# A change to a kernel

A Trainium2 kernel in Tile. Each change is traced through the code before it is run; then its result is given, and at the end why.

## The inputs

From the reference program:

~~~python
D_MODEL = 1024
BATCH = 1
SEQ = 512
DEPTH = 2
CTX_LEN = 256
GRID_W = 64
HEAD_DIM = 64
N_MIXERS = 4
GROUP_W = D_MODEL // N_MIXERS
MIX_HEADS = GROUP_W // HEAD_DIM
D_MIX = N_MIXERS * GROUP_W
D_FF = 2816
N_MOD = 9
ROPE_THETA = 10000.0
EPS = 1e-6
NEG_INF = -1e30
SWA_KV_HEADS = MIX_HEADS // 2
SWA_WINDOW = 128
SWA_BLOCK = 128
DN_CONV = 3
DN_CHUNK = 64
MLA_Q_RANK = D_MODEL // 4
MLA_KV_RANK = D_MODEL // 8
MLA_NOPE = 64
MLA_ROPE = 32
MLA_V = 64
MLA_BLOCK = 128
NA_KR = 8
NA_KC = 16
NA_QC = 16
NA_KSPAN = 2 * NA_QC
IN_SIZES = (GROUP_W, SWA_KV_HEADS * HEAD_DIM, SWA_KV_HEADS * HEAD_DIM,
            3 * GROUP_W, GROUP_W, 2 * MIX_HEADS, 2 * MIX_HEADS,
            MLA_Q_RANK, MLA_KV_RANK, MLA_ROPE,
            GROUP_W, GROUP_W, GROUP_W)
IN_PROJ = sum(IN_SIZES)
kernel_name = 'hybrid_parallel_heads_dit_block'
F32 = jnp.float32
_drawn_inputs = setup_inputs
def setup_inputs(seed: int = 0) -> dict:
    key = jax.random.key(seed)
    ks = iter(jax.random.split(key, 32))
    L, D = DEPTH, D_MODEL
    def nrm(shape, std):
        return std * jax.random.normal(next(ks), shape, F32)
    def gain(shape):
        return 1.0 + nrm(shape, 0.02)
    dt = jnp.exp(jax.random.uniform(next(ks), (L, 2, MIX_HEADS), F32, float(np.log(1e-3)), float(np.log(1e-1))))
    return {
        'x': nrm((BATCH, SEQ, D), 1.0),
        'c': nrm((BATCH, D), 1.0),
        'ctx': nrm((BATCH, CTX_LEN, D), 1.0),
        'c_ctx': nrm((D,), 1.0),
        'ada_w': nrm((L, D, N_MOD * D), 0.5 * D ** -0.5),
        'ada_b': nrm((L, N_MOD * D), 0.01),
        'norm1_g': gain((L, D)),
        'ffn1_wg': nrm((L, D, D_FF), D ** -0.5),
        'ffn1_wu': nrm((L, D, D_FF), D ** -0.5),
        'ffn1_wd': nrm((L, D_FF, D), D_FF ** -0.5),
        'norm2_g': gain((L, D)),
        'w_in': nrm((L, D, IN_PROJ), D ** -0.5),
        'swa_sink': nrm((L, MIX_HEADS), 0.5),
        'dn_conv_w': nrm((L, DN_CONV, 3 * GROUP_W), DN_CONV ** -0.5),
        'dn_a_log': jnp.log(jax.random.uniform(next(ks), (L, 2, MIX_HEADS), F32, 1.0, 16.0)),
        'dn_dt_bias': dt + jnp.log(-jnp.expm1(-dt)),
        'dn_norm_g': gain((L, HEAD_DIM)),
        'mla_q_norm_g': gain((L, MLA_Q_RANK)),
        'mla_w_uq': nrm((L, MLA_Q_RANK, MIX_HEADS * (MLA_NOPE + MLA_ROPE)), MLA_Q_RANK ** -0.5),
        'mla_kv_norm_g': gain((L, MLA_KV_RANK)),
        'mla_w_ukv': nrm((L, MLA_KV_RANK, MIX_HEADS * (MLA_NOPE + MLA_V)), MLA_KV_RANK ** -0.5),
        'na_rpb': nrm((L, MIX_HEADS, 2 * NA_KR - 1, 2 * NA_KC - 1), 0.1),
        'w_out': nrm((L, D_MIX, D), D_MIX ** -0.5),
        'norm3_g': gain((L, D)),
        'ffn2_wg': nrm((L, D, D_FF), D ** -0.5),
        'ffn2_wu': nrm((L, D, D_FF), D ** -0.5),
        'ffn2_wd': nrm((L, D_FF, D), D_FF ** -0.5),
        'final_norm_g': gain((D,)),
    }
def setup_inputs(seed=0):
    import zlib
    import numpy as np
    out = dict(_drawn_inputs(seed))
    spreads = {}
    factors = {'ada_b': 4.887,
     'norm1_g': 8.0,
     'norm2_g': 8.0,
     'swa_sink': 8.0,
     'dn_a_log': 3.386,
     'dn_norm_g': 8.0,
     'mla_q_norm_g': 8.0,
     'mla_w_uq': 2.77,
     'mla_kv_norm_g': 8.0,
     'na_rpb': 34.866,
     'norm3_g': 8.0,
     'final_norm_g': 9.828}
    for name, (base, spread) in spreads.items():
        noise = np.random.default_rng([zlib.crc32(name.encode()), seed]).standard_normal(out[name].shape)
        drawn = base * np.exp(spread * noise) if base else spread * noise
        out[name] = jnp.asarray(drawn.astype(out[name].dtype))
    for name, factor in factors.items():
        out[name] = (out[name] * factor).astype(out[name].dtype)
    return out
~~~

## The kernel

This version passes the check below. Parts that the changes do not touch are left out, as marked.

~~~python
# ... lines 1 to 4 stand in the diff
F32 = mybir.dt.float32
F32R = mybir.dt.float32r
BF16 = mybir.dt.bfloat16
ACTF = mybir.ActivationFunctionType
ALU = mybir.AluOpType
AX = mybir.AxisListType
PSUM = bass.MemoryType.PSUM
D = 1024
KD = 8
TX = 512
TC = 256
FF = 2816
NF = 22
GROUPS = [(0, 6), (6, 12), (12, 17), (17, 22)]
# ... lines 19 to 31 stand in the diff
        self.st = st
        self.ss = {}
        self.rings = ALLB
        self.wn, self.wsets = 0, None
        self.auxr, self.auxn = "r", 0
        self.side_x, self.side_o = "left", "right"
        e = st.enter_context
        self.const = e(tc.tile_pool(name="const", bufs=1))
        self.sm = e(tc.tile_pool(name="sm", bufs=2))
        self.ps = e(tc.tile_pool(name="ps", bufs=1, space=PSUM))
        self.bank = 0
        nc = self.nc
        self.ident = self.const.tile([128, 128], F32, name="ident")
        nc.sync.dma_start(out=self.ident, in_=I["ident"])
        self.ones = self.const.tile([128, 128], F32, name="ones")
        nc.vector.memset(self.ones, 1.0)
        self.mhalf = self.const.tile([128, 1], F32, name="mhalf")
        nc.vector.memset(self.mhalf, -0.5)
        self.gains = self.const.tile([128, 7, KD], F32, name="gains")
        nc.sync.dma_start(out=self.gains, in_=I["gains"])
        self.T = {"A": TX, "C": TC}
        self.mods = [self.const.tile([128, 72, 2], F32, name="mod%d" % l) for l in range(2)]
        self.modAs = [self.const.tile([128, 3, KD, 2], F32, name="modA%d" % l) for l in range(2)]
        self.modGs = [self.const.tile([128, 3, KD, 2], F32, name="modG%d" % l) for l in range(2)]
    def set_layer(self, l):
        self.mod, self.modA, self.modG = self.mods[l], self.modAs[l], self.modGs[l]
    def open_xn(self):
# ... lines 59 to 80 stand in the diff
            tags = tags if left else tags[1:] + tags[:1]
        else:
            tags = tags if left else tags[3:] + tags[:3]
        for t in tags:
            pool.tile([128, w], F32 if t[1] == "r" else F32R, tag=t, name=t)
    def psum(self, shape=(128, 512), name="pt", ring=None):
        if ring is None:
            ring = self.rings[self.bank % len(self.rings)]
            self.bank += 1
        return self.ps.tile(list(shape), F32, tag=ring, name=name, bufs=BANKS[ring])
# ... lines 91 to 93 left out
    def load_x(self):
        for p, src in (("A", "xT"), ("C", "cxT")):
            for k in range(0, KD, 4):
                self.nc.sync.dma_start(out=self.X[p][:, k:k + 4], in_=self.I[src][:, k:k + 4])
    def ada_prep(self):
        nc = self.nc
        raw = self.const.tile([128, KD, 2], F32, name="craw")
        nc.sync.dma_start(out=raw, in_=self.I["cT"])
        self.silc = self.const.tile([128, KD, 32], F32, name="silc")
        nc.vector.memset(self.silc, 0.0)
# ... lines 104 to 117 stand in the diff
            tp = self.ada_rows(acc)
            src = tp.rearrange("p s (g r) -> p g s r", r=32)[:, :, :, 0:2]
# ... lines 120 to 155 stand in the diff
    def ada_bias(self, l, c, src, ng):
        b = self.adab[:, l, c:c + 4 * ng].rearrange("p (g s o) -> p g s o", s=4, o=1).to_broadcast([128, ng, 4, 2])
        dst = self.mods[l][:, c:c + 4 * ng].rearrange("p (g s) r -> p g s r", s=4)
        self.nc.vector.tensor_tensor(dst, src, b, op=ALU.add)
    def mod_cols(self, l, j):
        nc = self.nc
        i = j // 3
        src = self.mods[l][:, j * 8:(j + 1) * 8]
        if j % 3 == 1:
            g = self.gains[:, 3 * l + i].rearrange("p (k o) -> p k o", o=1).to_broadcast([128, KD, 2])
            nc.vector.scalar_tensor_tensor(out=self.modAs[l][:, i], in0=src, scalar=1.0, in1=g, op0=ALU.add, op1=ALU.mult)
        elif j % 3 == 2:
            nc.vector.tensor_scalar(out=self.modGs[l][:, i], in0=src, scalar1=1.0 if i == 1 else 0.5, scalar2=None, op0=ALU.mult)
    def fill(self, n):
        for _ in range(n):
            if next(self.side, self) is self:
                return
    def unit(self, u):
        o, t = UNITS[u]
        return u[0], slice(o, o + t), t
    def units(self, parts, split=True):
        return [u for p in reversed(parts) for u in (("A0", "A1") if p == "A" and split else (p,))]
    def sumsq(self, u, m):
        nc = self.nc
        p, c, t = self.unit(u)
        if m == 0 and c.start == 0:
            self.ss[p] = self.fs.tile([128, self.T[p]], F32, tag="ss" + p, name="ss" + p, bufs=1)
        ss = self.ss[p][:, c]
# ... lines 184 to 190 stand in the diff
        nc = self.nc
        s = self.psum((128, nb), name="nsum", ring=ring)
        for b in range(nb):
            nc.tensor.matmul(s[:, b:b + 1], lhsT=ss[:, b * 128:(b + 1) * 128], rhs=self.ones[:, 0:1])
        r = self.rsqrt(s, [128, nb], dim)
        dg = self.sm.tile([128, nb, 128], F32, tag="dg%d" % nb, name="dg", bufs=1)
# ... lines 197 to 199 left out
        rb = self.psum((128, nb * 128), name="rb", ring=ring)
        nc.tensor.matmul(rb, lhsT=self.ones, rhs=dg.rearrange("p b c -> p (b c)"))
        return rb
    def rsqrt(self, src, shape, dim):
        nc = self.nc
        n = shape[1]
        v = self.sm.tile(shape, F32, tag="rsq_v%d" % n, name="rsv")
        nc.vector.tensor_scalar(out=v, in0=src, scalar1=1.0 / dim, scalar2=EPS, op0=ALU.mult, op1=ALU.add)
        r = self.sm.tile(shape, F32, tag="rsq_r%d" % n, name="rsr")
        nc.gpsimd.tensor_tensor(r, v, self.mhalf.to_broadcast(shape), op=ALU.pow)
        return r
    def norm(self, u, i):
        nc = self.nc
        p, c, t = self.unit(u)
# ... lines 214 to 223 stand in the diff
        nc = self.nc
        if eng == "A":
            nc.scalar.copy(hi, src)
        elif eng == "V":
            nc.vector.tensor_copy(hi, src)
        else:
# ... lines 230 to 235 stand in the diff
        self.nc.sync.dma_start(out=raw[:, :w], in_=ap)
        hi = self.wp.tile([128, self.ww], F32R, tag="wh" + n, name="wh")
# ... lines 238 to 310 stand in the diff
        rb = self.rstd_bc(self.ss["A"][:, c], t // 128, D, NR)
        for k in range(KD):
            x = self.X["A"][:, k, c]
            nc.vector.scalar_tensor_tensor(out=x, in0=x, scalar=self.gains[:, 6, k:k + 1], in1=rb,
                                           op0=ALU.mult, op1=ALU.mult)
            if k % 2:
                nc.sync.dma_start(out=self.O["out"][k - 1:k + 1, :, c].rearrange("k p t -> p k t"), in_=self.X["A"][:, k - 1:k + 1, c])
def pack(inp):
    import numpy as np
    a = {k: np.asarray(v) for k, v in inp.items()}
    L = 2
    c = np.ascontiguousarray
    col = lambda v: v.reshape(v.shape[:-1] + (-1, 128))
# ... lines 324 to 332 left out
    up = np.stack([np.stack([a[f"ffn{i}_wg"], a[f"ffn{i}_wu"]], 1) for i in (1, 2)], 1)
    r["wgu"] = c(up.reshape(L, 2, 2, KD, 128, NF, 128).transpose(0, 1, 5, 4, 2, 3, 6)).reshape(L, 2, NF, 128, 2, 1024)
    dn = np.stack([a["ffn1_wd"], a["ffn2_wd"]], 1)
# ... lines 336 to 339 left out
class Mix:
    def t3(self, name, shape=(128, 768), dt=F32):
# ... lines 342 to 346 left out
    def mix_consts(self):
        nc = self.nc
        I = self.I
# ... lines 350 to 353 left out
        nc.sync.dma_start(out=self.sink, in_=I["sink"])
# ... lines 355 to 362 left out
        self.mlag = self.const.tile([128, 2, 3], F32, name="mlag")
        nc.sync.dma_start(out=self.mlag, in_=I["mlag"])
    def proj(self, l, ch, parts, M=128, perm=False, halves=False):
        wh, wl = self.weight(self.I["win"][l, ch], 1024)
# ... lines 367 to 381 stand in the diff
        for p, t in ps.items():
            o = 0 if p == "A" else TX
            self.nc.scalar.copy(dst[:, o:o + self.T[p]], t[:dst.shape[0]])
    def store(self, l, ch, parts, perm=False, fn=ACTF.Copy):
        u = self.t3("ev")
        for p, ps in self.proj(l, ch, parts, 128, perm).items():
            o = 0 if p == "A" else TX
            self.nc.scalar.activation(u[:, o:o + self.T[p]], ps, fn)
        w = 768 if len(parts) == 2 else TX
        self.nc.sync.dma_start(out=self.ud[ch, :, 0:w], in_=u[:, 0:w])
    def keep(self, ch, rows, w, src):
        nc = self.nc
        r = slice(*rows)
        hi, lo = self.t3("eh", dt=F32R), self.t3("el", dt=F32R)
# ... lines 396 to 411 left out
    def store_pair(self, l, ch, parts, perm=False, rope=False):
        nc = self.nc
        ps = self.proj(l, ch, parts, 128, perm)
        src = {0 if p == "A" else TX: t for p, t in ps.items()}
# ... lines 416 to 426 left out
    def mla_up(self, l, need):
        nc = self.nc
        ud = self.ud
        both = ["A", "C"]
# ... lines 431 to 433 left out
        def normed(chs, parts, dim, gi):
            ww = 768 if "C" in parts else TX
            us = []
# ... lines 437 to 444 left out
            for u in us[1:]:
                sq = self.t3("lsq")
# ... lines 447 to 470 left out
        for g in range(4):
            wh, wl = self.weight(self.I["wukv"][l, :, g * 128:(g + 1) * 128], 128)
            src = {}
# ... lines 474 to 586 left out
    def scores(self, hd, kb):
        nc = self.nc
        tp = self.tp
# ... lines 590 to 601 left out
        if kb is None:
            st = self.psum((128, 2, TC), name="stc")
            for j in range(2):
                mm(st[:, j], 4 + j, TX, 768, True)
            src, n, q0 = st.rearrange("p a c -> p (a c)"), 512, 0
        else:
# ... lines 608 to 610 left out
            st = self.psum((128, n), name="st")
            mm(st, kb, q0 * 128, q1 * 128, not local)
            src = st
            if local:
# ... lines 615 to 618 left out
                if bias is not None:
                    src = tp.tile([128, 512], F32, tag="sb", name="sb", bufs=2)[:, :n]
# ... lines 621 to 667 left out
    def attentions(self, l, need):
        nc = self.nc
        tp = self.tp
# ... lines 671 to 721 left out
        H = [load(0), load(1)]
        for _ in self.row_max(H[0]):
# ... lines 724 to 728 left out
        side = []
# ... lines 730 to 756 left out
def mix_pack(inp, r):
    import numpy as np
    a = {k: np.asarray(v) for k, v in inp.items()}
    L = 2
# ... lines 761 to 765 left out
    chunks = [np.concatenate([w[:, :, 1536:1552], z(16), kr, kr[:, :, sw], z(32)], 2)]
# ... lines 767 to 811 left out
    S = np.zeros((L, 128, 4, 384), np.float32)
    T = np.zeros((L, 128, 4, 384), np.float32)
# ... lines 814 to 830 left out
class DN:
    def dn_const(self, pool, keep):
        nc = self.nc
        I = self.I
# ... lines 835 to 843 left out
    def dn_tokens(self, l, need, dp, dt):
# ... lines 845 to 847 left out
        tok = [dp.tile([128, 6, 256], F32, name=n) for n in ("Kt", "Qt", "Vt")]
        for i in range(6):
            parts = ["A", "C"] if need or i not in (2, 3) else ["A"]
# ... lines 851 to 871 left out
    def dn_gates(self, l, ab, gp, dt):
# ... lines 873 to 875 left out
        S = [128, 6, 8]
# ... lines 877 to 882 left out
        nc.scalar.activation(e, a, ACTF.Exp, scale=-1.0)
# ... lines 884 to 920 left out
    def dn_prep(self, l, need, tok, ab, late, dp, dt):
# ... lines 922 to 946 left out
        for j, T in enumerate((K, Q)):
            n = 6 if j == 0 else nm
            v = dt.tile([128, 24], F32, tag="kv", name="kv")
            for m in range(0, n, 2):
                sq = dt.tile([128, 8, 64], F32, tag="tg", name="sqk", bufs=2)
# ... lines 952 to 978 left out
        def invert(d):
# ... lines 980 to 996 left out
            M = big[:, 0:1024].rearrange("p (i j) -> p i j", i=32)
            nc.vector.transpose(M if d == 0 else M.rearrange("p j c -> p c j"), DC.rearrange("p u c -> p c u"))
            T = big[:, 1024:2048].rearrange("p (i j) -> p i j", i=32)
            nc.vector.memset(T, 0.0)
            nc.vector.memset(T.rearrange("p i j -> p (i j)")[:, 0:1024:33], 1.0)
            for i in range(31):
                yield
                R, C = 31 - i, i + 1
# ... lines 1005 to 1017 left out
    def dn_chain(self, l, need, tok, prep, pc):
        nc = self.nc
        ident = self.ident
        ps = lambda shape, name: self.psum(shape, name, ring="d")
        nm = 6 if need else 4
        K, Q, V = tok
        beta, eg, egn, IB, Tc, A21 = prep
# ... lines 1025 to 1033 left out
        order = [(4, 5, 0, 1, 2, 3), (5, 4, 3, 2, 1, 0)]
        state = [None, None]
        done = {}
        def chain(d):
            for mi in range(6):
# ... lines 1039 to 1087 left out
                B = pc.tile([128, 2, 2, 64], F32, tag="bt", name="B")
                nc.scalar.copy(B, mb[:, 1])
                if outp:
# ... lines 1091 to 1102 left out
                    P = pc.tile([128, 4, 64], F32, tag="P", name="P")
# ... lines 1104 to 1113 left out
                for n in ((0, 1), (1, 0))[d]:
                    S = state[d]
# ... lines 1116 to 1118 left out
                    S1 = pc.tile([128, 2, 64], F32, tag="S%d" % d, name="S", bufs=3)
# ... lines 1120 to 1152 left out
    def dn_out(self, m, Oa, ng, pc):
# ... lines 1154 to 1157 left out
        sq = pc.tile([128, 4, 64], F32, tag="P", name="osq")
# ... lines 1159 to 1170 left out
def dn_pack(inp, r):
    import numpy as np
    a = {k: np.asarray(v) for k, v in inp.items()}
    L = 2
# ... lines 1175 to 1189 left out
    r["dnng"] = c(np.tile(a["dn_norm_g"], (1, 2)).T)
    return r
class Kern(Net, Mix, DN):
    def run(self):
        tc, nc = self.tc, self.nc
        self.xd = {q: tc.dram_tile([128, KD, t], F32, name="xd" + q) for q, t in self.T.items()}
        self.yd = [tc.dram_tile([128, 768], F32, name="yd%d" % k) for k in range(KD)]
        self.ud = tc.dram_tile([UR, 128, 768], F32, name="ud")
        ch = [10, 11, 12, 14, 15, 16, 17] + list(range(UQ, UK))
        self.hl = {c: tc.dram_tile([2, 192 if c < UQ else 96, 768], F32, name="hl%d" % c) for c in ch}
        self.mk = tc.dram_tile([2, 4, 96, 768], F32, name="mk")
# ... lines 1201 to 1224 stand in the diff
                        self.norm(u, 0)
                    self.second_half(0, both, then)
# ... lines 1227 to 1237 stand in the diff
        nc = self.nc
# ... lines 1239 to 1254 stand in the diff
            x = self.X[p][:, m, c]
            nc.vector.scalar_tensor_tensor(out=x, in0=acc, scalar=self.modG[:, 1, m, r:r + 1], in1=x,
                                           op0=ALU.mult, op1=ALU.add)
            self.sumsq(u, m)
        n1 = NK[l]
        banks = {(p, m): self.psum((128, self.T[p]), "wo", ring) for (p, m), ring in
                 zip([(p, m) for p in parts for m in range(n1)], "ddrrpp")}
        ks = (2, 3, 0, 1, 6, 7, 4, 5)
        for i, k in enumerate(ks):
            wh, wl = self.weight(self.I["woutk%d" % l][k], n1 * 128)
            take(k)
            for p in reversed(parts):
# ... lines 1267 to 1276 left out
        def rest(u, m, wh, wl):
            acc = self.psum((128, self.unit(u)[2]), name="wo")
            for i, k in enumerate(ks):
                c = slice(k * 128, k * 128 + 128)
                mm(acc, u, k, wh[:, c], wl[:, c], i == 0, i == KD - 1)
            close(acc, u, m)
        for m in range(n1, KD - 2):
            w = load(m)
            for p in reversed(parts):
                rest(p, m, *w)
        w = [load(m) for m in (KD - 2, KD - 1)]
        due = None
        for u in self.units(parts):
            for j in range(2):
                rest(u, KD - 2 + j, *w[j])
                if due and j == 0:
# ... lines 1293 to 1299 stand in the diff
        qp = both if need else ["A"]
        sx, so = self.side_x, self.side_o
        pool = lambda st, n, b, side: st.enter_context(tc.tile_pool(name=n, bufs=b, side=side, reuse_waits="tile"))
        part = lambda ch: qp if ch in (10, 11, 14, 15, 20, 21) else both
        def store(ch):
            if ch in self.hl:
                self.store_pair(l, ch, part(ch), perm=ch >= 14, rope=ch < 13)
            else:
                self.store(l, ch, part(ch), perm=14 <= ch < 20, fn=ACTF.Silu if ch >= 20 else ACTF.Copy)
        self.rings = "pr"
        with ExitStack() as keep:
# ... lines 1311 to 1314 left out
            with ExitStack() as sx_st:
# ... lines 1316 to 1320 left out
                with ExitStack() as st:
# ... lines 1322 to 1326 left out
                    ab = dt.tile([128, 6, 16], F32, name="ab")
# ... lines 1328 to 1331 left out
                    tok = self.dn_tokens(l, need, dp, dt)
                    prep, steps = self.dn_prep(l, need, tok, ab, late, dp, dt)
                    todo = [20, 21, 13, 12, 10, 11, 18, 16, 14, 19, 17, 15]
                    def fill(n):
                        for _ in range(n):
                            next(steps, None)
# ... lines 1338 to 1351 left out
                pc = pool(keep, "pc", 2, so)
            self.close_xn()
            self.rings = "p"
            with ExitStack() as st:
# ... lines 1356 to 1359 left out
                nc.gpsimd.dma_start(out=self.masks, in_=self.I["masks"])
                chain = self.dn_chain(l, need, tok, prep, pc)
                att = self.attentions(l, need)
                n = 0.0
                for _ in chain:
                    n += STEPS
                    while n >= 1:
                        n -= 1
                        next(att, None)
                self.auxr = "rd"
                for _ in att:
                    pass
                self.auxr = "r"
# ... lines 1373 to 1379 stand in the diff
def trace(tc, I, O):
    with ExitStack() as st:
        Kern(tc, I, O, st).run()
def pack_all(inputs):
    import numpy as np
# ... lines 1385 to 1391 left out
    return {k: np.ascontiguousarray(r[k]) for k in _INS}
def kernel(**inputs):
    import numpy as np
# ... lines 1395 to 1401 stand in the diff
        trace(tc, I, O)
    r = run_bass_kernel_spmd(nc, [arrays], core_ids=[0])
    out = np.asarray(r.results[0]["out"]).reshape(D, TX)
    return np.ascontiguousarray(out.T).reshape(1, TX, D)
~~~

## The check

Each version is built for the chip and then run in the instruction-level simulator with its race detector on. The run must end, and the outputs must be finite and agree with the reference within bounds. A version can fail by a data race, a semaphore race, a deadlock, NaN or inf, wrong values, a read of memory that it has not written, or a refusal by the build. The simulator fills memory that was never written with NaN and refuses most reads of bytes that still belong to an earlier tile. Tile gives a tile its slot at its first write; tiles of one tag take their slots in the order in which the code first writes them, while other ready work may be reordered; a deadlock over slots is found when the kernel is built.

## Change 1, to the kernel above

~~~diff
--- before.py
+++ after.py
@@ -1,4 +1,5 @@
 from contextlib import ExitStack
+from itertools import chain
 import concourse.bass as bass
 import concourse.tile as tile
 from concourse import mybir
@@ -19,13 +20,23 @@
 EPS = 1e-6
 WB, AB = 6, 5
 AL = 3
-NS, LAG = [0, 2, 2, 2], 2
+LAG = 2
 NR = "r"
 SSV, SSM = ("A1",), 5
+RB, BB, WAIT = 4, 5, 3
 PASSES = {1: [["A0"], ["A1"]], 2: [["C"], ["A0"], ["A1"]]}
+GROUPS2 = [(f, f + 3) for f in range(0, 18, 3)] + [(18, 22)]
+SLOTS = 7
 UNITS = {"A": (0, 512), "A0": (0, 256), "A1": (256, 256), "C": (0, 256)}
 BANKS = {"p": 4, "r": 2, "d": 2}
 ALLB = "ppd"
+class Cols:
+    def __init__(self, tiles):
+        self.tiles = tiles
+    def __getitem__(self, ix):
+        c = ix[1]
+        i = c.start // 512
+        return self.tiles[i][:, c.start - 512 * i:c.stop - 512 * i]
 class Net:
     def __init__(self, tc, I, O, st):
         self.tc, self.nc, self.I, self.O = tc, tc.nc, I, O
@@ -59,22 +70,32 @@
         self.side_x, self.side_o = self.side_o, self.side_x
         self.xnp = self.tc.tile_pool(name="xn", bufs=1, side=self.side_x, reuse_waits="tile")
         p = self.xnp.__enter__()
-        self.XNh, self.XNl = {}, {}
-        for q, t in self.T.items():
-            self.XNh[q] = p.tile([128, KD, t], F32R, name="xnh" + q)
-            self.XNl[q] = p.tile([128, KD, t], F32R, name="xnl" + q)
+        self.XN = {w: [p.tile([128, 4, 2, 384], F32R, name="xn%s%d" % (w, i)) for i in range(2)] for w in "hl"}
+    def xn(self, w, u, k):
+        return self.tok(self.XN[w][k // 4][:, k % 4], u)
+    def tok(self, t, u):
+        return {"A": t[:, :, 0:256], "C": t[:, :, 256:384], "A0": t[:, 0, 0:256], "A1": t[:, 1, 0:256]}[u]
+    def two(self, t, u):
+        return t.rearrange("p (h t) -> p h t", h=2) if len(u) == 1 else t
     def close_xn(self):
         self.xnp.__exit__(None, None, None)
-    def ffn_pools(self, st):
+    def ffn_pools(self, st, both):
         e = lambda n, b, s: st.enter_context(self.tc.tile_pool(name=n, bufs=b, side=s, reuse_waits="tile"))
-        self.weights(e("wp", 3, self.side_x), 1024)
-        self.fs = e("fs", 2, self.side_x)
+        if not both:
+            self.weights(e("wp", 3, self.side_x), 1024)
+            self.fs = e("fs", 2, self.side_x)
+        else:
+            self.wp, self.wblk = e("wp", 1, self.side_x), True
+            self.raws = 0
+            self.fs = e("fs", 2, self.side_x)
         p = e("xp", 1, self.side_o)
         self.X = {q: p.tile([128, KD, t], F32, name="x" + q) for q, t in self.T.items()}
-        self.hp = e("hp", 8, self.side_o)
+        self.hp = e("hp", 4 if both else 8, self.side_o)
+        if both:
+            self.tp7 = e("t7", 1, self.side_o)
         self.wa = e("wa", WB, self.side_o)
     def weights(self, pool, w, sets=None):
-        self.wp, self.ww, self.wsets, self.wn = pool, w, sets, -1
+        self.wp, self.ww, self.wsets, self.wn, self.wblk = pool, w, sets, -1, False
         tags = ["wr", "wh", "wl"] if sets is None else ["w%s%d" % (t, n) for n in range(sets) for t in "rhl"]
         left = self.side_x == "left"
         if sets is None:
@@ -104,14 +125,17 @@
         nc.scalar.activation(self.silc[:, :, 0:2], raw, ACTF.Silu)
         self.adab = self.const.tile([128, 2, 72], F32, name="adab")
         nc.sync.dma_start(out=self.adab, in_=self.I["adab"])
-    def ada(self, l):
+    def ada(self, l, j0, j1):
         nc = self.nc
         load = lambda q, t, k, c: q.dma_start(out=t, in_=self.I["ada_w"][l, k * 128:(k + 1) * 128, c:c + 512])
-        if l == 0:
-            acc = self.psum(name="adaacc")
+        if l == 0 and j0 == 0:
+            acc = self.psum(name="adaacc", ring="r")
             for k in range(KD):
                 for g in range(4):
-                    w = self.hp.tile([128, 768], F32, tag=("hh", "hl")[g % 2], name="adaw")[:, :512]
+                    if g == 3:
+                        w = self.wp.tile([128, 1024], F32, tag="wr", name="adaw", bufs=RB)[:, :512]
+                    else:
+                        w = self.hp.tile([128, 768], F32, tag=("hh", "hl")[g % 2], name="adaw")[:, :512]
                     load(nc.sync, w, k, g * 512)
                     nc.tensor.matmul(acc[32 * g:32 * g + 32, :], lhsT=self.silc[:, k], rhs=w,
                                      start=(k == 0), stop=(k == KD - 1), tile_position=(0, 32 * g))
@@ -120,36 +144,39 @@
             self.ada_bias(l, 0, src, 4)
             self.mod_cols(l, 1)
             yield
-        for j in range(2 if l == 0 else 0, 9):
-            acc = [self.wa.tile([128, 512], F32, tag="acc", name="adaacc", bufs=AB) for _ in range(4)]
+        for j in range(2 if l == 0 and j0 == 0 else j0, j1):
+            acc = [self.wa.tile([128, 512], F32, tag="acc", name="adaacc", bufs=self.ab) for _ in range(4)]
             for k in range(KD):
                 for g in range(2):
-                    w = self.wa.tile([128, 512], F32, tag="wa", name="adaw")
+                    w = self.wa.tile([128, 512], F32, tag="wa", name="adaw", bufs=self.wb)
                     if l == 0 and j == 2 and k < WB // 2:
-                        nc.gpsimd.tensor_copy(w[:, 0:1], self.XNl["A"][:, KD - 1, 0:1].bitcast(F32))
+                        nc.gpsimd.tensor_copy(w[:, 0:1], self.xn("l", "A1", KD - 1)[:, 0:1].bitcast(F32))
                     load(nc.gpsimd, w, k, j * 1024 + g * 512)
-                    for v in range(2):
-                        t, c = acc[2 * g + v], self.silc[:, k, v:v + 1]
-                        if k == 0:
-                            nc.vector.tensor_scalar(out=t, in0=w, scalar1=c, scalar2=None, op0=ALU.mult)
-                        else:
-                            nc.vector.scalar_tensor_tensor(out=t, in0=w, scalar=c, in1=t, op0=ALU.mult, op1=ALU.add)
+                    t, c = acc[2 * g:2 * g + 2], [self.silc[:, k, v:v + 1] for v in range(2)]
+                    if k == 0:
+                        nc.vector.tensor_scalar(out=t[0], in0=w, scalar1=c[0], scalar2=None, op0=ALU.mult)
+                        nc.scalar.activation(t[1], w, ACTF.Copy, scale=c[1])
+                    else:
+                        nc.vector.scalar_tensor_tensor(out=t[0], in0=w, scalar=c[0], in1=t[0], op0=ALU.mult, op1=ALU.add)
+                        nc.scalar.activation(w, w, ACTF.Copy, scale=c[1])
+                        nc.gpsimd.tensor_tensor(t[1], t[1], w, op=ALU.add)
                 yield
             for _ in range(AL):
                 yield
-            ps = self.psum(name="adasum")
+            ps = self.psum(name="adasum", ring="r")
             for i in range(4):
                 nc.tensor.matmul(ps[32 * i:32 * i + 32], lhsT=self.ones[:, 0:32], rhs=acc[i], tile_position=(0, 32 * i))
             tp = self.ada_rows(ps)
             src = tp.rearrange("p s (g v r) -> p g s v r", g=2, v=2)[:, :, :, :, 0]
             self.ada_bias(l, j * 8, src, 2)
             self.mod_cols(l, j)
+            self.adone.add((l, j))
             yield
     def ada_rows(self, acc):
         nc = self.nc
-        sb = self.fs.tile([128, 768], F32, tag="h32", name="adasb")[:, :512]
+        sb = self.wa.tile([128, 512], F32, tag="wa", name="adasb", bufs=self.wb)
         nc.scalar.copy(sb, acc)
-        tp = self.psum((128, 4, 128), name="adatp")
+        tp = self.psum((128, 4, 128), name="adatp", ring="r")
         for s in range(4):
             nc.tensor.transpose(tp[:, s], sb[:, s * 128:(s + 1) * 128], self.ident)
         return tp
@@ -184,7 +211,7 @@
         if m == 0:
             nc.scalar.activation(ss, self.X[p][:, m, c], ACTF.Square)
         else:
-            sq = self.fs.tile([128, TX], F32, tag="sq", name="sq")[:, :t]
+            sq = self.fs.tile([128, TX], F32, tag="sq", name="sq", bufs=1 if self.wblk else 2)[:, :t]
             nc.scalar.activation(sq, self.X[p][:, m, c], ACTF.Square)
             (nc.vector if u == "A" or (u in SSV and m >= SSM) else nc.gpsimd).tensor_tensor(ss, ss, sq, op=ALU.add)
     def rstd_bc(self, ss, nb, dim, ring=None):
@@ -214,10 +241,14 @@
         r = 0 if p == "A" else 1
         rb = self.rstd_bc(self.ss[p][:, c], t // 128, D, NR)
         for k in range(KD):
-            a = self.fs.tile([128, self.T[p]], F32, tag="nt" + p, name="nt")[:, :t]
+            if self.wblk:
+                a = self.fs.tile([128, 384], F32, tag="u2", name="nt")[:, :t]
+            else:
+                a = self.fs.tile([128, self.T[p]], F32, tag="nt" + p, name="nt")[:, :t]
             nc.vector.scalar_tensor_tensor(out=a, in0=self.X[p][:, k, c], scalar=self.modA[:, i, k, r:r + 1], in1=rb,
                                            op0=ALU.mult, op1=ALU.mult)
-            hi, lo, sh = self.XNh[p][:, k, c], self.XNl[p][:, k, c], self.mod[:, 3 * i * 8 + k, r:r + 1]
+            hi, lo, sh = self.xn("h", u, k), self.xn("l", u, k), self.mod[:, 3 * i * 8 + k, r:r + 1]
+            a = self.two(a, u)
             nc.scalar.activation(hi, a, ACTF.Identity, bias=sh)
             nc.vector.scalar_tensor_tensor(out=lo, in0=a, scalar=sh, in1=hi.bitcast(F32), op0=ALU.add, op1=ALU.subtract)
     def split(self, src, hi, lo, eng="A", leng="V"):
@@ -230,6 +261,14 @@
             nc.gpsimd.tensor_copy(hi, src)
         (nc.vector if leng == "V" else nc.gpsimd).tensor_tensor(lo, src, hi.bitcast(F32), op=ALU.subtract)
     def weight(self, ap, w):
+        if self.wblk:
+            if w <= 512:
+                raw = self.wp.tile([128, 512], F32, tag="wd", name="wd", bufs=2)
+            else:
+                raw = self.wp.tile([128, 1024], F32, tag="wr", name="wr", bufs=RB)
+            self.nc.sync.dma_start(out=raw[:, :w], in_=ap)
+            bs = [self.block(raw[:, c:min(w, c + 512)]) for c in range(0, w, 512)]
+            return Cols([b[0] for b in bs]), Cols([b[1] for b in bs])
         self.wn += 1
         n = "" if self.wsets is None else str(self.wn % self.wsets)
         raw = self.wp.tile([128, self.ww], F32, tag="wr" + n, name="wr")
@@ -238,73 +277,206 @@
         lo = self.wp.tile([128, self.ww], F32R, tag="wl" + n, name="wl")
         self.split(raw[:, :w], hi[:, :w], lo[:, :w])
         return hi, lo
-    def mm3(self, out, wh, wl, xh, xl, start, stop):
-        nc = self.nc
-        nc.tensor.matmul(out, lhsT=wh, rhs=xh, start=start, stop=False)
-        nc.tensor.matmul(out, lhsT=wh, rhs=xl, start=False, stop=False)
-        nc.tensor.matmul(out, lhsT=wl, rhs=xh, start=False, stop=stop)
-    def ffn(self, l, i, parts, fill=0, save=(), then=None, ns=0):
+    def block(self, src):
+        w = src.shape[-1]
+        hi = self.wp.tile([128, 512], F32R, tag="bh", name="wh", bufs=BB)
+        lo = self.wp.tile([128, 512], F32R, tag="bl", name="wl", bufs=BB)
+        self.split(src, hi[:, :w], lo[:, :w])
+        return hi, lo
+    def mm3(self, out, wh, wl, xh, xl, start, stop, more=False):
+        nc = self.nc
+        nc.tensor.matmul(out, lhsT=wh, rhs=xh, start=start, stop=False, skip_group_check=more)
+        nc.tensor.matmul(out, lhsT=wh, rhs=xl, start=False, stop=False, skip_group_check=more)
+        nc.tensor.matmul(out, lhsT=wl, rhs=xh, start=False, stop=stop, skip_group_check=more)
+    def ffn(self, l, i, then, ns):
         nc = self.nc
         fi = 0 if i == 0 else 1
-        gate = self.modG
         up, dn = self.I["wgu"], self.I["wd"]
-        tt = sum(self.T[p] for p in parts)
         for gi, (f0, f1) in enumerate(GROUPS):
             H = []
             for f in range(f0, f1):
                 W = [self.weight(up[l, fi, f, :, j], 1024) for j in range(2)]
-                hh = self.hp.tile([128, 768], F32R, tag="hh", name="hh")
-                hl = self.hp.tile([128, 768], F32R, tag="hl", name="hl")
-                h32 = self.fs.tile([128, 768], F32, tag="h32", name="h32")
-                for p in reversed(parts):
-                    if p == "C":
-                        gu = self.psum((128, 2, TC), name="guC")
-                        ps = [gu[:, 0], gu[:, 1]]
-                    else:
-                        ps = [self.psum(name="gA"), self.psum(name="uA")]
-                    for u in self.units([p], f < ns):
-                        _, c, t = self.unit(u)
-                        for j in range(2):
-                            wh, wl = W[j]
-                            for k in range(KD):
-                                self.mm3(ps[j][:, c], wh[:, k * 128:(k + 1) * 128], wl[:, k * 128:(k + 1) * 128],
-                                         self.XNh[p][:, k, c], self.XNl[p][:, k, c], k == 0, k == KD - 1)
-                    self.fill(fill)
-                    t = self.T[p]
-                    o = 0 if p == "A" else TX
-                    sg = self.fs.tile([128, t], F32, tag="nt" + p, name="sg")
-                    nc.scalar.activation(sg, ps[0], ACTF.Silu)
-                    nc.vector.tensor_tensor(h32[:, o:o + t], sg, ps[1], op=ALU.mult)
-                    self.split(h32[:, o:o + t], hh[:, o:o + t], hl[:, o:o + t], "A")
+                hh = self.hp.tile([128, 768], F32R, tag="hh", name="hh")[:, :TX]
+                hl = self.hp.tile([128, 768], F32R, tag="hl", name="hl")[:, :TX]
+                h32 = self.fs.tile([128, 768], F32, tag="h32", name="h32")[:, :TX]
+                ps = [self.psum(name="gA"), self.psum(name="uA")]
+                for u in self.units(["A"], f < ns):
+                    c = self.unit(u)[1]
+                    for j in range(2):
+                        wh, wl = W[j]
+                        for k in range(KD):
+                            self.mm3(self.two(ps[j][:, c], u), wh[:, k * 128:(k + 1) * 128], wl[:, k * 128:(k + 1) * 128],
+                                     self.xn("h", u, k), self.xn("l", u, k), k == 0, k == KD - 1)
+                sg = self.fs.tile([128, TX], F32, tag="ntA", name="sg")
+                nc.scalar.activation(sg, ps[0], ACTF.Silu)
+                nc.vector.tensor_tensor(h32, sg, ps[1], op=ALU.mult)
+                self.split(h32, hh, hl, "A")
                 H.append((hh, hl))
             nf = f1 - f0
             last = gi == len(GROUPS) - 1
             due = []
-            for us in PASSES[len(parts)] if last else [self.units(parts, False)]:
+            for us in PASSES[1] if last else [["A"]]:
                 for m in range(KD):
                     if due and m >= LAG:
                         then(due.pop(0))
                     wh, wl = self.weight(dn[l, fi, m, :, f0:f1].rearrange("p f c -> p (f c)"), nf * 128)
                     for v in us:
-                        p, cols, t = self.unit(v)
-                        o = cols.start if p == "A" else TX
-                        r = 0 if p == "A" else 1
+                        _, cols, t = self.unit(v)
                         acc = self.psum((128, t), name="dacc")
                         for c in range(nf):
                             hh, hl = H[c]
                             self.mm3(acc, wh[:, c * 128:(c + 1) * 128], wl[:, c * 128:(c + 1) * 128],
-                                     hh[:, o:o + t], hl[:, o:o + t], c == 0, c == nf - 1)
-                        x = self.X[p][:, m, cols]
-                        nc.vector.scalar_tensor_tensor(out=x, in0=acc, scalar=gate[:, i, m, r:r + 1], in1=x,
+                                     hh[:, cols], hl[:, cols], c == 0, c == nf - 1)
+                        x = self.X["A"][:, m, cols]
+                        nc.vector.scalar_tensor_tensor(out=x, in0=acc, scalar=self.modG[:, i, m, 0:1], in1=x,
                                                        op0=ALU.mult, op1=ALU.add)
                         if last:
                             self.sumsq(v, m)
-                            if p in save:
-                                nc.gpsimd.dma_start(out=self.xd[p][:, m, cols], in_=x)
                 if last:
                     due += us
         for u in due:
             then(u)
+    def ffn2(self, l, i, fill, save, then):
+        nc = self.nc
+        fi = 0 if i == 0 else 1
+        up, dn, gate = self.I["wgu"], self.I["wd"], self.modG
+        H = {}
+        def hid(f):
+            H[f] = [self.hp.tile([128, 768], F32R, tag=t, name=t).rearrange("p (h t) -> p h t", h=2) for t in ("hh", "hl")]
+            return H[f]
+        W = [self.weight(up[l, fi, 0, :, j], 1024) for j in range(2)]
+        temps = {kk: [self.hp.tile([128, 768], F32, tag=t, name="x" + t).rearrange("p (k c) -> p k c", k=2)
+                      for t in ("hh", "hh", "hl", "hl")] for kk in (0, 2)}
+        hh, hl = hid(0)
+        for u in self.units(["A", "C"]):
+            gu = self.psum((128, 2, TC), name="gu", ring="p")
+            for j in range(2):
+                wh, wl = W[j]
+                for k in range(KD):
+                    self.mm3(self.two(gu[:, j], u), wh[:, k * 128:(k + 1) * 128], wl[:, k * 128:(k + 1) * 128],
+                             self.xn("h", u, k), self.xn("l", u, k), k == 0, k == KD - 1)
+            sg = self.fs.tile([128, 384], F32, tag="sg", name="sg")[:, :TC]
+            h = self.fs.tile([128, 384], F32, tag="s1", name="h")[:, :TC]
+            nc.scalar.activation(sg, gu[:, 0], ACTF.Silu)
+            nc.vector.tensor_tensor(h, sg, gu[:, 1], op=ALU.mult)
+            self.split(self.two(h, u), self.tok(hh, u), self.tok(hl, u))
+        self.sums7(temps)
+        def down(f0, f1, m, us, last):
+            nf = f1 - f0
+            while (l, 3 * i + 2) not in self.adone:
+                self.fill(1)
+            wh, wl = self.weight(dn[l, fi, m, :, f0:f1].rearrange("p f c -> p (f c)"), nf * 128)
+            for v in us:
+                p, cols, t = self.unit(v)
+                r = 0 if p == "A" else 1
+                acc = self.psum((128, t), name="dacc", ring=None if last else "d")
+                for f in range(f0, f1):
+                    c = slice((f - f0) * 128, (f - f0) * 128 + 128)
+                    self.mm3(self.two(acc, v), wh[:, c], wl[:, c], self.tok(H[f][0], v), self.tok(H[f][1], v), f == f0, f == f1 - 1)
+                x = self.X[p][:, m, cols]
+                nc.vector.scalar_tensor_tensor(out=x, in0=acc, scalar=gate[:, i, m, r:r + 1], in1=x,
+                                               op0=ALU.mult, op1=ALU.add)
+                if last:
+                    self.sumsq(v, m)
+                    if p in save:
+                        nc.gpsimd.dma_start(out=self.xd[p][:, m, cols], in_=x)
+        order = sorted((SLOTS * (f - 1) + 2 * n, f, n) for f in range(1, NF) for n in range(SLOTS))
+        chunks, tasks, gi = {}, [], 0
+        for t, f, n in order:
+            if n == 0:
+                chunks[f] = self.chunk7(up[l, fi, f], hid, f)
+            next(chunks[f], None)
+            if n == SLOTS - 1 and f == GROUPS2[gi][1] - 1 and f < NF - 1:
+                tasks += [(t + WAIT, *GROUPS2[gi], m) for m in range(KD)]
+                gi += 1
+            if tasks and tasks[0][0] <= t:
+                down(*tasks.pop(0)[1:], ("C", "A"), False)
+            if n in fill:
+                self.fill(1)
+        for k in tasks:
+            down(*k[1:], ("C", "A"), False)
+        due = []
+        for us in PASSES[2]:
+            for m in range(KD):
+                if due and m >= LAG:
+                    then(due.pop(0))
+                down(*GROUPS2[-1], m, us, True)
+            due += us
+        for u in due:
+            then(u)
+    def sums7(self, temps):
+        nc = self.nc
+        self.T7 = {w: [self.tp7.tile([128, 4, 384], F32R, name="t%s%d" % (w, n)) for n in range(3)] for w in "hl"}
+        for c in (slice(256, 384), slice(0, 256)):
+            for kk in (0, 2):
+                ks = slice(kk, kk + 2)
+                x12, x22, x11, x21 = [t[:, :, c] for t in temps[kk]]
+                for x, i, j, e in ((x12, 0, 1, nc.vector), (x22, 1, 1, nc.vector), (x11, 0, 0, nc.gpsimd), (x21, 1, 0, nc.gpsimd)):
+                    e.tensor_tensor(x, *[self.XN[w][i][:, ks, j, c].bitcast(F32) for w in "hl"], op=ALU.add)
+                nc.vector.tensor_tensor(x11, x12, x11, op=ALU.subtract)
+                nc.vector.tensor_tensor(x12, x22, x12, op=ALU.subtract)
+                nc.vector.tensor_tensor(x22, x22, x11, op=ALU.subtract)
+                nc.gpsimd.tensor_tensor(x21, x21, x22, op=ALU.subtract)
+                for x, n in ((x22, 1), (x11, 0), (x12, 2)):
+                    self.split(x, *[self.T7[w][n][:, ks, c] for w in "hl"])
+                self.split(x21, *[self.XN[w][0][:, ks, 1, c] for w in "hl"])
+    def chunk7(self, ap, hid, f):
+        nc = self.nc
+        raw = []
+        for j in range(2):
+            t = self.wp.tile([128, 1024], F32, tag="wr", name="wr", bufs=RB)
+            nc.sync.dma_start(out=t, in_=ap[:, j])
+            raw += [t[:, 0:512], t[:, 512:1024]]
+        A11, A12, A21, A22 = raw
+        T = lambda n: [self.T7[w][n] for w in "hl"]
+        B = lambda i, j: [self.XN[w][i][:, :, j] for w in "hl"]
+        s = lambda: self.wp.tile([128, 512], F32, tag="ws", name="ws", bufs=4)
+        small = lambda tag: self.fs.tile([128, 384], F32, tag=tag, name=tag)
+        def product(bank, src, x, first):
+            wh, wl = self.block(src)
+            for k in range(4):
+                c = slice(k * 128, k * 128 + 128)
+                self.mm3(bank, wh[:, c], wl[:, c], x[0][:, k], x[1][:, k], first and k == 0, k == 3, True)
+        add = lambda e, o, a, b, op=ALU.add: e.tensor_tensor(o, a, b, op=op)
+        a = self.psum((128, 384), name="pa", ring="p")
+        product(a, A11, B(0, 0), True)
+        s1 = small("s1")
+        nc.scalar.copy(s1, a)
+        yield
+        b = self.psum((128, 384), name="pb", ring="p")
+        S1, S2 = s(), s()
+        add(nc.gpsimd, S1, A21, A22)
+        add(nc.gpsimd, S2, S1, A11, ALU.subtract)
+        product(b, S2, T(1), True)
+        u2 = small("u2")
+        add(nc.vector, u2, b, s1)
+        yield
+        c = self.psum((128, 384), name="pc", ring="p")
+        product(c, S1, T(0), True)
+        add(nc.gpsimd, S2, A12, S2, ALU.subtract)
+        yield
+        S3 = s()
+        add(nc.gpsimd, S3, A11, A21, ALU.subtract)
+        product(b, S3, T(2), False)
+        u3 = small("u3")
+        add(nc.vector, u3, b, s1)
+        add(nc.vector, u3, c, u3)
+        yield
+        product(a, A12, B(1, 0), False)
+        sg = small("sg")
+        nc.scalar.activation(sg, a, ACTF.Silu)
+        yield
+        product(c, S2, B(1, 1), False)
+        add(nc.vector, u2, c, u2)
+        nc.scalar.activation(u2, u2, ACTF.Silu)
+        hh, hl = hid(f)
+        add(nc.vector, u3, u2, u3, ALU.mult)
+        self.split(u3, hh[:, 1], hl[:, 1])
+        yield
+        product(b, A22, B(0, 1), False)
+        add(nc.vector, s1, b, s1)
+        add(nc.vector, s1, sg, s1, ALU.mult)
+        self.split(s1, hh[:, 0], hl[:, 0])
     def final(self, u):
         nc = self.nc
         _, c, t = self.unit(u)
@@ -367,15 +539,17 @@
         out = {}
         for p in reversed(parts):
             ps = self.psum((128, self.T[p]), name="pj")
-            for u in self.units([p], halves):
+            for u in self.units([p], halves or (perm and p == "A")):
                 c = self.unit(u)[1]
-                o, v = ps[:M, c], lambda a: a[:, c]
                 if perm and p == "A":
-                    o = o.rearrange("p (b r c) -> p b r c", b=4, r=8)
-                    v = lambda a: a.rearrange("p (r b c) -> p b r c", b=4, r=8)
+                    h = int(u[1])
+                    o = ps[:M].rearrange("p (b r c) -> p b r c", b=4, r=8)[:, :, 4 * h:4 * h + 4]
+                    v = lambda a: a.rearrange("p (r b c) -> p b r c", b=4, r=4)
+                else:
+                    o, v = self.two(ps[:M, c], u), lambda a: a
                 for k in range(KD):
                     self.mm3(o, wh[:, k * 128:k * 128 + M], wl[:, k * 128:k * 128 + M],
-                             v(self.XNh[p][:, k]), v(self.XNl[p][:, k]), k == 0, k == KD - 1)
+                             v(self.xn("h", u, k)), v(self.xn("l", u, k)), k == 0, k == KD - 1)
             out[p] = ps
         return out
     def evac(self, ps, dst):
@@ -1201,24 +1375,26 @@
         both = ["A", "C"]
         self.mix_consts()
         self.ada_prep()
+        self.adone = set()
         for l in range(2):
             need = l == 0
             parts = both if need else ["A"]
             self.open_xn()
             with ExitStack() as st:
-                self.ffn_pools(st)
+                self.ab, self.wb = 4, 3
+                self.ffn_pools(st, True)
                 if l == 0:
                     self.load_x()
-                    self.side = self.ada(0)
+                    self.side = self.ada(0, 0, 8)
                     self.fill(1)
                     self.set_layer(0)
-                    for u in self.units(both, NS[0] > 0):
+                    for u in self.units(both):
                         for m in range(KD):
                             self.sumsq(u, m)
-                    for u in self.units(both, NS[0] > 0):
+                    for u in self.units(both):
                         self.norm(u, 0)
                 else:
-                    self.side = self.ada(1)
+                    self.side = chain(self.ada(0, 8, 9), self.ada(1, 0, 3))
                     def then(u):
                         self.fill(80)
                         self.set_layer(1)
@@ -1227,11 +1403,13 @@
                 def then(u):
                     self.fill(80)
                     self.norm(u, 1)
-                self.ffn(l, 0, both, FILL[0] if l == 0 else 0, parts, then, NS[2 * l])
+                if l == 1:
+                    self.side = self.ada(1, 3, 9)
+                self.ffn2(l, 0, FILL[l], parts, then)
             self.mixers(l, need)
         self.open_xn()
         with ExitStack() as st:
-            self.ffn_pools(st)
+            self.ffn_pools(st, False)
             self.second_half(1, ["A"], self.final)
         self.close_xn()
     def second_half(self, l, parts, then):
@@ -1239,16 +1417,18 @@
         def take(k):
             for p in parts:
                 o, t = (0, TX) if p == "A" else (TX, TC)
-                y = self.fs.tile([128, 768], F32, tag="h32", name="yl")[:, :t]
+                y = (self.hp.tile([128, 768], F32, tag="hh", name="yl") if self.wblk else
+                     self.fs.tile([128, 768], F32, tag="h32", name="yl"))[:, :t]
                 nc.sync.dma_start(out=y, in_=self.yd[k][:, o:o + t])
-                xh, xl = self.XNh[p][:, k], self.XNl[p][:, k]
                 if p == "A" and k >= 6:
                     y = y.rearrange("p (b r c) -> p b r c", b=4, r=8)
-                    xh, xl = [x.rearrange("p (r b c) -> p b r c", r=8, b=4) for x in (xh, xl)]
-                self.split(y, xh, xl, "A")
+                    for h in range(2):
+                        xh, xl = [self.xn(w, "A%d" % h, k).rearrange("p (r b c) -> p b r c", r=4, b=4) for w in "hl"]
+                        self.split(y[:, :, 4 * h:4 * h + 4], xh, xl, "A")
+                else:
+                    self.split(self.two(y, p), self.xn("h", p, k), self.xn("l", p, k), "A")
         def mm(acc, u, k, wh, wl, first, last):
-            p, c, t = self.unit(u)
-            self.mm3(acc, wh, wl, self.XNh[p][:, k, c], self.XNl[p][:, k, c], first, last)
+            self.mm3(self.two(acc, u), wh, wl, self.xn("h", u, k), self.xn("l", u, k), first, last)
         def close(acc, u, m):
             p, c, t = self.unit(u)
             r = 0 if p == "A" else 1
@@ -1293,7 +1473,10 @@
                     self.norm(due, 2)
             due = u
         self.norm(due, 2)
-        self.ffn(l, 2, parts, FILL[1] if l == 0 else 0, (), then, NS[2 * l + 1])
+        if l == 0:
+            self.ffn2(l, 2, FILL[1], (), then)
+        else:
+            self.ffn(l, 2, then, 2)
     def mixers(self, l, need):
         tc, nc = self.tc, self.nc
         both = ["A", "C"]
@@ -1373,7 +1556,7 @@
         self.rings = ALLB
 STEPS = 1.0
 PREP, NST, LAST = (2, 3), 3, 1
-FILL = (2, 3)
+FILL = ((0, 2, 4, 6), (0, 2, 4))
 NK = (3, 6)
 _INS = ["xT", "cxT", "cT", "ada_w", "adab", "gains", "ident", "wgu", "wd", "win", "cs_swa", "cs_mla", "sink",
         "masks", "rpbS", "rpbT", "mlag", "wuq", "wukv", "woutk0", "woutm0", "woutk1", "woutm1", "dn_m", "dn_tri", "dn_neg", "dn_i2", "convw", "dngate", "dnng"]
@@ -1395,7 +1578,7 @@
     import concourse.bacc as bacc
     from concourse.bass_utils import run_bass_kernel_spmd
     arrays = pack_all(inputs)
-    nc = bacc.Bacc("TRN2", target_bir_lowering=False, num_devices=1)
+    nc = bacc.Bacc("TRN2", target_bir_lowering=False, num_devices=1, dynamic_dma_scratch_size=2048)
     I = {k: nc.dram_tensor(k, v.shape, mybir.dt.from_np(v.dtype), kind="ExternalInput").ap() for k, v in arrays.items()}
     O = {"out": nc.dram_tensor("out", (KD, 128, TX), F32, kind="ExternalOutput").ap()}
     with tile.TileContext(nc, schedule_with_timeline_sim=True) as tc:
~~~

### Trace

1. The hunks in order.
- Imports `chain` from itertools. Constants: `NS` goes, `LAG=2`, `RB=4, BB=5, WAIT=3`, `GROUPS2`, `SLOTS=7`; class `Cols`.
- `open_xn`: XN becomes four tiles [128,4,2,384], F32R; helpers `xn`, `tok`, `two`.
- `ffn_pools(both)`: `hp` bufs 4, new pool `t7`, block weights `wblk`.
- `ada(l,j0,j1)`: bank ring "r", an fp32 `wr` tile, split work on ACT and Pool, `adone`; `ada_rows` takes tag "wa".
- `sumsq`, `norm`: a bufs change and a tag change. `weight`, `block`, `mm3(more)`.
- `ffn` cut to A only; `ffn2`, `sums7`, `chunk7` added (Strassen-Winograd, seven products).
- `proj` by halves; `run`, `second_half` rewired; `FILL`; DMA scratch 2048.

2. Name check. `from itertools import chain` is at module level. In `mixers`, `chain = self.dn_chain(...)` is local there, and `def chain(d)` is local to `dn_chain`. `run` uses `chain(self.ada(0,8,9), self.ada(1,0,3))` and assigns no `chain`. `self.wblk` is set True in `ffn_pools(both)`, False in `weights`. In mixers `self.weight` is used after `self.weights(...)`, presumably in left-out lines 1316 to 1331; those lines are unchanged and the old kernel needed a pool of its own too, so `wblk` becomes False there. NS has no remaining use: `self.ffn(l, 2, then, 2)` passes the number. FILL[l] is a tuple tested by `n in fill`.

3. Column layout. XN[w][k//4][:, k%4] is [128,2,384]. Tokens: A0 = half 0, columns 0:256; A1 = half 1, 0:256; C = both halves, 256:384. "A" gives [128,2,256], 512 tokens in order. `two(t,u)` folds only one-letter units, so C 256 becomes (2,128). `norm` for A0: `a` [128,256] to [128,256]; for C: (2,128) both. PSUM `gu[:, j]` of 256 folds to (2,128). Agrees.

4. The Winograd algebra. Weight blocks: `ap[:, j]` is [128,1024], j the k-halves or gate/up? Pack: reshape (L,2,2,KD,128,NF,128) has dims l, ffn, gate/up, k, row, f, col; transpose (0,1,5,4,2,3,6) gives l, ffn, f, row, gate/up, k, col. So j=0 is gate, and columns 0:512 are k 0..3. A11 = gate k-low, A12 = gate k-high, A21 = up low, A22 = up high. B(i,j) = XN i (k half), token half j. Products: a = A11·B11, then + A12·B21 gives gate on half 0. Winograd: S1=A21+A22, S2=S1-A11, S3=A11-A21, S4=A12-S2. T1=B12-B11, T2=B22-T1, T3=B22-B12, T4=T2-B21.
`sums7`: x12=XN[0][:,1]=B12, x22=XN[1] half 1=B22, x11=B11, x21=XN[1] half 0=B21. x11 := x12-x11 = T1. x12 := x22-x12 = T3. x22 := x22-x11 = T2. x21 := x21-x22 = B21-T2 = -T4. T7: 1 holds T2, 0 holds T1, 2 holds T3; XN[0] half 1 holds -T4.
P1=A11B11, P6=S2T2, P5=S1T1, P7=S3T3, P3=S4·B22, P4=A22·T4. C12=P1+P6+P5+P3; C21=P1+P6+P7-P4; C22=P1+P6+P7+P5.

5. `chunk7`: s1=P1; b=P6; u2=b+s1. c=P5. b then += P7 (first False); u3 = b+s1 = P1+P6+P7, then + c = C22. a += A12B21: sg=silu(C11). c += S4·B(1,1)=P3, so c=P5+P3; u2 += c gives C12; silu(C12) times C22, hidden half 1. b += A22·B(0,1) = -P4: s1 = C21, times sg, half 0. All seven correct. The line `add(nc.gpsimd, S2, A12, S2, SUB)` gives S4, after product b took the old S2.

6. PSUM accumulation into banks after a read, with `first` False: start is False on the continuing products. `stop=k==3` each; the PSUM page says `last_mm` has no effect, and flags 0 add where the bit is set. Bank a, b, c have ring p, 4 banks. Could another matmul with start in the same bank clear the bits? A bank is one tile's, live until its last access. In `product` with first True only k==0, hi×hi starts; good. `skip_group_check` exists for this purpose.

7. Ring p slots: chunks allocate a,b,c. Order: t=7(f-1)+2n, so chunk f runs n=6 at 7(f-1)+12, chunk f+1 starts at 7f = 7(f-1)+7. Live: chunk f bank a is last touched at slot n=4 (offset 8); b at n=6 (12); c at n=5 (10). Next chunk a at 7, b at 9, c at 11. At offset 7: a,b,c of f live plus the new a: 4. At 9: a done at 8, new b: b,c,a',b' = 4. At 11: c done at 10; new c': b,a',b',c' = 4. Tile gives tiles round the free slots; fine. `down` with ring "d", 2 banks. ada uses "r" and norm ring "r". `acc` in ada_rows: ps and tp both "r", 2 banks; `norm` uses s and rb in "r": sequential.

8. Could `down` deadlock? It loops `while (l,3i+2) not in self.adone: self.fill(1)`. For l=0,i=0 key (0,2): ada(0,0,8) adds at j=2. For i=2: key (0,8). `self.side=ada(0,0,8)` only gives j up to 7! But second_half(0,...) runs in l=1's loop, where side is `chain(ada(0,8,9), ada(1,0,3))`. (0,8) is added. `mod_cols` j=6,7 done before. l=1,i=0: key (1,2), in the chain before `ada(1,3,9)` starts; `then` does fill(80) before set_layer(1) and norm. Yields for j: 8+3+1 = 12; four js = 48 ≤ 80, drained. ada(1,0,3): the condition `l == 0 and j0 == 0` is False for l=1, and for ada(0,8,9) j0=8 starts at 8. Good. ada(0,0,8): in `then` fill(80): 1+6·12=73 total, so drained. The mixers need j 3..5, and norm(u,1) needs 3,4, after fill(80). Is ada(1,3,9) drained? In ffn2 l=1, `then` fill(80) covers 72. gate is captured as `self.modG`, set by set_layer; ffn2(0,2) runs with layer 0 until `then`. In its last passes, then sets layer 1 while downs continue, but `gate` is the captured tile. `down` key uses `l`. modG contents for (0,8) are written by program order before first `down`. Good.

9. Slots of hh/hl, bufs 4. ada at start takes hh, hl; transient. second_half takes hh for yl. In ffn2: temps take two hh and two hl for each kk, so all 4 of each? kk 0: hh,hh,hl,hl; kk 2 likewise: 4 hh, 4 hl objects. Then `hid(0)` takes a fifth of each. First writes: hid(0) is written before sums7 writes temps, though allocated later. Slot is given at first write. hid(0) takes 1; temps then need 4 more with 4 buffers. Groups need H[0..2] with later hids. Is temps kk=0 finished when kk=2 is written?

10. Follow sums7: for c in two column ranges, for kk (0,2): temps[0] is used with c=256:384, then temps[2], then temps[0] again with c=0:256. So temps[0] (2 hh, 2 hl) and temps[2] (2 hh, 2 hl) are both live across the loop, 4 hh, while hid(0)'s hh is live until group 0's down, which comes after sums7. That is five live tiles in tag hh with bufs 4. Does the order of first writes relieve it? H[0] is written before sums7 and is read by `down(0,3,...)`, far after. So temps[2]'s second hh has no slot until H[0] is released, whose reader follows chunks 1 and 2, which read T7 written by sums7: a cycle. But `temps` comprehension: `for t in ("hh","hh","hl","hl")` for kk in (0,2): 4 hh. Each tile is [128,768] viewed as k=2, c=384. x12,x22 use hh, x11,x21 use hl.

11. Correction check on the buffer count: `self.hp = e("hp", 4 if both else 8)`. `tile` here has no bufs argument, so 4. Two hh per kk, two kk: 4, plus H[0]. Does the count at the constants agree? GROUPS2's last group has 4 hidden tiles f=18..21, needing 4; groups of 3 plus the next chunk's: 4. Temps + H[0] = 5 > 4. Is H[0] perhaps written after the temps release? `self.split(self.two(h,u), self.tok(hh,u), ...)` stands before `self.sums7(temps)`. Here the stated rule, slots at first write, in code order, decides: H[0] takes one slot first; x12 and x22 of kk 0 take two; x12 of kk 2 takes the fourth; x22 of kk 2 waits.12. Test that claim again. Does temps[0]'s second column range need temps[2]? `c=0:256, kk=0` reads XN rows ks 0:2 and writes T7 rows 0:2 and XN[0] rows 0:2, other bytes than kk=2. It makes no first write in tag hh or hl. The waiting x22 therefore does not hold it: this is ready work that may be reordered, temps[0] finishes, its slots free, and x22 of kk 2 is written. Step 10's cycle opens. Vector, Pool and ACT orders are chosen with it.

13. Later slots of hh. Group 0 tasks come at t=19+3=22, one per entry, entries at 22 to 29; hid(3) is at 24 (fourth slot), hid(4) at 31, after all eight. Middle: group 1 ends at 40, downs 43 to 50, hid(6) 45, hid(7) 52. Last: group (15,18) ends at 124, downs 127 to 134, hid(18) 129, hid(19) 136. Fits.
`wr`: two per chunk, live offsets 0 to 12, next at 7, the one after at 14: 4. `ws`: S2 until 10, next S1,S2 at 9: at most 3. `s1` until 12: 2. Blocks: W holds 4 of 5. `wd` takes 384 or 512 columns, legal.

14. Space per partition: XN 49152, X 24576, hp 24576, t7 36864, wa 14336, wp 16384+4096+20480+8192=49152, fs 3072+2048+12288=17408. Sum 216064. With 229376 less 2048 scratch, about 11,100 stays for `const` and `sm`. Printed consts are about 5 KiB; the mixer consts are left out, so the total cannot be formed. It is tight.

15. `norm` after the last chunk rewrites every unit of XN, including XN[0] half 1 that held -T4, for C, A0 and A1. `proj` with perm writes rows 4h to 4h+4 of r, both halves; the A0 group has ended when A1's start clears bank bits. Pool operands in `ada` and `sums7` are all SBUF. The in-place ACT write of `w` follows Vector's read by Tile's tracking. The Trainium skill's PSUM page allows a synchronised read mid-group, which a, b and c rely on.

16. Weighing: algebra, banks, slots and `adone` all close. The remaining doubts are SBUF space and the 2048-byte scratch, neither decided by printed lines. The riskiest new access is the four-slot use of hh by temps beside H[0], closed by the independence of `kk` rows under `for c ...: for kk in (0, 2)`. The forecast is a pass, with a build refusal or a slot deadlock next.

Verdict before the run: it passes the check (chance of passing: 70 in 100).

### Result

The version passed the check. It also gave the right result on a Trainium2 chip.

## Why change 1 passed

A near version read memory that it had not written, or went out of bounds:

~~~text
RuntimeError: Attempt to read data for sbuf tensor modG0_76 (id: 14) accessed memory that's uninitialized
~~~

From that version to this one (the hunks that bear on the fault; 6 others are left out):

~~~diff
--- before.py
+++ after.py
@@ -170,4 +171,5 @@
             self.ada_bias(l, j * 8, src, 2)
             self.mod_cols(l, j)
+            self.adone.add((l, j))
             yield
     def ada_rows(self, acc):
@@ -338,5 +340,5 @@
         nc = self.nc
         fi = 0 if i == 0 else 1
-        up, dn = self.I["wgu"], self.I["wd"]
+        up, dn, gate = self.I["wgu"], self.I["wd"], self.modG
         H = {}
         def hid(f):
@@ -362,4 +364,6 @@
         def down(f0, f1, m, us, last):
             nf = f1 - f0
+            while (l, 3 * i + 2) not in self.adone:
+                self.fill(1)
             wh, wl = self.weight(dn[l, fi, m, :, f0:f1].rearrange("p f c -> p (f c)"), nf * 128)
             for v in us:
@@ -371,5 +375,5 @@
                     self.mm3(self.two(acc, v), wh[:, c], wl[:, c], self.tok(H[f][0], v), self.tok(H[f][1], v), f == f0, f == f1 - 1)
                 x = self.X[p][:, m, cols]
-                nc.vector.scalar_tensor_tensor(out=x, in0=acc, scalar=self.modG[:, i, m, r:r + 1], in1=x,
+                nc.vector.scalar_tensor_tensor(out=x, in0=acc, scalar=gate[:, i, m, r:r + 1], in1=x,
                                                op0=ALU.mult, op1=ALU.add)
                 if last:
@@ -388,6 +392,6 @@
             if tasks and tasks[0][0] <= t:
                 down(*tasks.pop(0)[1:], ("C", "A"), False)
-            if n % 2 == 0:
-                self.fill(fill)
+            if n in fill:
+                self.fill(1)
         for k in tasks:
             down(*k[1:], ("C", "A"), False)
@@ -1372,4 +1376,5 @@
         self.mix_consts()
         self.ada_prep()
+        self.adone = set()
         for l in range(2):
             need = l == 0
@@ -1550,5 +1557,5 @@
 STEPS = 1.0
 PREP, NST, LAST = (2, 3), 3, 1
-FILL = (1, 2)
+FILL = ((0, 2, 4, 6), (0, 2, 4))
 NK = (3, 6)
 _INS = ["xT", "cxT", "cT", "ada_w", "adab", "gains", "ident", "wgu", "wd", "win", "cs_swa", "cs_mla", "sink",
~~~

The easiest place to break is the first `down` of `ffn2(0, 0)`, which reads `gate[:, 0, 0, r:r + 1]`. `mod_cols` writes those bytes only when the side generator finishes j = 2.

Tile orders a read only after writes already traced, so the generator must have got that far in code order. After the opening `fill(1)`, j = 2 needs 12 more resumptions: eight k yields, three `AL` yields, then the one that runs `mod_cols`.

The first task is due at 19 + `WAIT` = 22. Fills before it are 4 from chunk 1, 4 from chunk 2, 2 from chunk 3 and 1 from chunk 4, so 11. `down` runs before that trip's own fill.

The near version had the same 11 fills and no guard: one short. Its message names `modG0`, uninitialized, the tensor this gate read takes. Here `while (l, 3 * i + 2) not in self.adone` supplies the twelfth. The rule comes from the code and the message. The kernel before the change made 24 fills (2 per part, two parts, six f) before its first down.

Capturing `gate` also matters: `then` calls `set_layer(1)` while layer-0 downs of the last passes remain. The near version read `self.modG` there, which would give layer 1's gates (not run).

The trace in hindsight. Step 8 decided it: it tested that the `adone` loop ends for each key, and noted the captured gate. It never counted 11 fills against 12, so it did not show what the loop prevents, and step 16 called the `hh` slots the riskiest access instead.

Step 10 is false: "a cycle". The second column range of `temps[0]` does not depend on `temps[2]`, so its slots can free; step 12 corrects this, and the build agrees.

Step 2 ("presumably") guessed at left-out lines about `weights` in the mixers. Step 14 left `const` and `sm` partly open; its 216064 bytes recount correctly. The pass settles the SBUF space, the 2048 scratch and the slots for this build.

To carry over. When a generator interleaved by `fill` produces values that a loop consumes, count its resumptions up to the producing write against the fills traced before the first read. Check also that an attribute switched by a callback is captured before the last passes.
